# A change to a kernel

A Trainium2 kernel in Tile. Each change is traced through the code before it is run; then its result is given, and at the end why.

## The inputs

From the reference program:

~~~python
D_MODEL = 1024
BATCH = 1
SEQ = 1024
DEPTH = 1
NSA_HEADS = 8
NSA_KV_HEADS = 2
NSA_HEAD_DIM = 64
NSA_GROUP = NSA_HEADS // NSA_KV_HEADS
NSA_WIDTH = NSA_HEADS * NSA_HEAD_DIM
CMP_BLOCK = 32
CMP_STRIDE = 16
SLC_BLOCK = 64
SLC_TOPK = 16
WINDOW = 512
Q_BLOCK = 128
FORCE_SCORE = 1e4
NEG_INF = -1e30
RWKV_HEADS = 8
RWKV_HEAD_DIM = 64
RWKV_WIDTH = RWKV_HEADS * RWKV_HEAD_DIM
DECAY_RANK = 64
ICLR_RANK = 64
VRES_RANK = 32
GATE_RANK = 128
LNX_EPS = 1e-5 * RWKV_HEAD_DIM
D_FF = 2816
CONV_WIDTH = 3
EPS = 1e-6
NSA_Q_COLS = NSA_WIDTH
NSA_KV_COLS = NSA_KV_HEADS * NSA_HEAD_DIM
NSA_GATE_COLS = NSA_HEADS * 3
RWKV_SPLITS = (RWKV_WIDTH, RWKV_WIDTH, RWKV_WIDTH, DECAY_RANK, ICLR_RANK, GATE_RANK)
RWKV_COLS = sum(RWKV_SPLITS)
MERGE_COLS = 2 * D_MODEL
IN_SPLITS = (NSA_Q_COLS, NSA_KV_COLS, NSA_KV_COLS, NSA_KV_COLS, NSA_KV_COLS, NSA_KV_COLS, NSA_KV_COLS, NSA_GATE_COLS, RWKV_COLS, MERGE_COLS)
IN_COLS = sum(IN_SPLITS)
kernel_name = 'nsa_rwkv7_gated_hybrid'
~~~

The reference program's inputs, by name, type and shape:

~~~text
x: float32 [1, 1024, 1024]
norm_mix: float32 [1, 1024]
norm_ffn: float32 [1, 1024]
w_in: float32 [1, 1024, 5144]
qk_gain: float32 [1, 4, 64]
cmp_pe: float32 [1, 2, 32, 64]
cmp_w1: float32 [1, 2, 32, 64, 64]
cmp_w2: float32 [1, 2, 64, 64]
rwkv_mu: float32 [1, 1792]
rwkv_w0: float32 [1, 512]
rwkv_w_up: float32 [1, 64, 512]
rwkv_a0: float32 [1, 512]
rwkv_a_up: float32 [1, 64, 512]
rwkv_g_up: float32 [1, 128, 512]
rwkv_k_k: float32 [1, 512]
rwkv_k_a: float32 [1, 512]
rwkv_r_k: float32 [1, 8, 64]
rwkv_ln_w: float32 [1, 512]
rwkv_ln_b: float32 [1, 512]
vres_v0: float32 [0, 512]
vres_v1: float32 [0, 512, 32]
vres_v2: float32 [0, 32, 512]
proj_nsa: float32 [1, 512, 1024]
proj_rwkv: float32 [1, 512, 1024]
w_out: float32 [1, 1024, 1024]
ffn_up: float32 [1, 1024, 5632]
ffn_conv: float32 [1, 3, 5632]
ffn_down: float32 [1, 2816, 1024]
~~~

## The kernel

This version passes the check below. Parts that the changes do not touch are left out, as marked.

~~~python
from contextlib import ExitStack
import numpy as np
import concourse.bass as bass
import concourse.tile as tile
from concourse import mybir
F32 = mybir.dt.float32
FR = mybir.dt.float32r
F16 = mybir.dt.float16
BF = mybir.dt.bfloat16
AF = mybir.ActivationFunctionType
ALU = mybir.AluOpType
AX = mybir.AxisListType
PSUM = bass.MemoryType.PSUM
DRAM = bass.MemoryType.DRAM
S = 1024
EPS = 1e-6
LNX_EPS = 1e-5 * 64
NEG = -1e30
RATE1 = 1.0
RSH = 22000
RL = (3, 4)
LOL = (0, 0, 0, 0)
HF = 1
T0 = 0
FT0 = ("PP", "MM")
RATE2 = 0.15
NB2, NB4 = 4, 2
SP1 = 3
LB = dict(zk=2, lw=2)
KB = dict(AR=3, GRB=3, X=2, UV=3, BK=2, GA=2, bonus=3)
SOLV = 1
ENG = dict(kk="V", kh="G", ka="G", e1="G", t1="V", c3="V", b1="V", b0="V", yc="V", uv="V", wt="A", tz="G", w1="A", w2="A")
WTAG = "B"
FST = None
RBANK = {"P": [0, 1]}
PF1, PF2, UW, BOFF = 10000, 10000, 300, 500
SOLP = ()
LAG = 1
NMF = 8
PHM = 3
PHA = ()
NZS = 3
KY = (0, 1, 0, 0, 0)
OTAG = "A"
RTAG = "M"
VPA = 3
VPB = 1
VAT = (0, 0, 1)
PKT = "MM"
QPOS = (1, 1)
MARK = (3, 1, 2, 0)
NPOOL = ()
YE = 3
# ... lines 54 to 59 stand in the diff
NE = 6
WV = (3, 99, 1)
WK = (0, 200)
LV = 20
NEW = 4
TSTEPS = [(0, 0), (0, 1), (1, 1), (2, 2), (2, 3), (3, 3)]
PFD = 3
DSEQ = "nnsnsnsn"
GD = 6
GT = 7
GE = 6
GV = 0
HL = 2
FO = (12, 13, "L", 0, "L", 8, "L", 4, "L")
LY = (3,)
KL = 2
NK = (4, 5, 6, 7, 0, 1, 2, 3)
XT = ("hhi_6", "hlo_5", "hlo_6", "hlo_7")
HT = ("hhi_4", "hlo_4", "hhi_5", "hhi_0", "hhi_7", "hlo_0", "hhi_1", "hlo_1", "hhi_2", "hlo_2", "hhi_3", "hlo_3", "hhi_6",
      "hlo_5", "hlo_6", "hlo_7")
CW = -0.5 * float(np.exp(-0.5))
LN2 = 0.6931471805599453
PAR = {}
_n = 0
for _k, _c in (("norm_mix", 8), ("norm_ffn", 8), ("gain", 4), ("mu", 14), ("w0", 4), ("a0", 4), ("k_k", 4),
               ("k_a", 4), ("r_k", 4), ("ln_w", 4), ("ln_b", 4), ("conv", 132), ("sel", 3)):
    PAR[_k] = (_n, _c)
    _n += _c
NPAR = _n
CST = {}
_n = 0
for _k, _c in (("ident", 128), ("blk", 128), ("mdT", 128), ("meT", 128), ("md", 128), ("me", 128),
               ("mcT", 1024), ("mc", 512), ("gm", 128), ("i64", 64)):
    CST[_k] = (_n, _c)
    _n += _c
NCST = _n
NMB = CST["gm"][0]
def _cols(a):
    return np.ascontiguousarray(a.reshape(-1, 128).T)
def layout(inp):
    f = np.float32
    d = {}
# ... lines 102 to 139 left out
    d["cw2"] = np.ascontiguousarray(inp["cmp_w2"][0])
    p = ar(128)
    blk = (p[:, None] // 64 == p[None, :] // 64).astype(f)
    key, tok = p[:, None], p[None, :]
    mdT = np.where(key > tok, NEG, 0.0)
    meT = np.where(key <= tok, NEG, 0.0)
    n64 = ar(64)
    mcT = np.where(16 * p[:, None] + 31 > ar(S)[None, :], NEG, 0.0)
    mc = mcT[:64].T.reshape(8, 128, 64).transpose(1, 0, 2).reshape(128, 512)
    s64, t64 = p[:, None] % 64, n64[None, :]
    gm = np.concatenate([s64 < t64, s64 <= t64], 1)
    i64 = s64 == t64
    c = {"gm": gm, "i64": i64, "ident": np.eye(128), "blk": blk, "mdT": mdT, "meT": meT, "md": mdT.T, "me": meT.T, "mcT": mcT, "mc": mc}
    d["cst"] = np.ascontiguousarray(np.concatenate([c[k] for k in CST], 1).astype(f))
    return d
def build(tc, D, dbg=None, upto=99):
    nc = tc.nc
    V, A, G, T = nc.vector, nc.scalar, nc.gpsimd, nc.tensor
    dbg = dbg or {}
    def load(t, src):
        return nc.sync.dma_start(t, src)
    with ExitStack() as ctx:
        def pool(name, bufs=1, space=None, stack=ctx, **kw):
            if space is not None:
                kw["space"] = space
            return stack.enter_context(tc.tile_pool(name=name, bufs=bufs, **kw))
        cp = pool("cst")
        pp = pool("ps", 1, PSUM)
        wp = pool("w")
        dr = pool("dram", 1, DRAM)
        cst_f = cp.tile([128, 256], F32, name="cst_f")
        load(cst_f, D["cst"][:, 0:256])
        ident, blk = cst_f[:, 0:128], cst_f[:, 128:256]
        par = cp.tile([128, NPAR], F32, name="par")
        load(par, D["par"])
        def P(name, j=0):
            o = PAR[name][0]
            return par[:, o + j:o + j + 1]
        ones = cp.tile([128, 128], F32, name="ones")
        G.memset(ones, 1.0)
        lnw = cp.tile([128, 1], F32, name="lnw")
        A.preload_act_table_set("natural_log_exp_and_others")
        A.activation(lnw, ones[:, 0:1], AF.Ln)
# ... lines 183 to 192 stand in the diff
            b.append(b.pop(0))
            return pp.tile([128, 512], F32, name="ps" + tag, tag=f"bank{b[-1]}", bufs=1)
        def ktiles(p, name):
            return [p.tile([128, 512], FR, name=f"{name}_{k}", tag=f"{name}_{k}") for k in range(8)]
        hst = [ExitStack(), ExitStack()]
        hhi, hlo = [None, None], [None, None]
        for h in (1, 0):
            hp = pool(f"h{h}", 1, stack=hst[h])
            hhi[h], hlo[h] = ktiles(hp, "hhi"), ktiles(hp, "hlo")
            if h == 1:
                FP = {"h": hp, "f": pool("fill", 1, stack=hst[1])}
            else:
                pst = ExitStack()
                prep = pool("pre", 1, stack=pst, side="right")
        H = [slice(0, 512), slice(512, 1024)]
        def rstd_of(h, pss, rstd):
            A.activation(rstd[:, H[h]], pss, AF.Ln, bias=epst[:, 0:1], scale=1.0 / 1024)
            A.activation(rstd[:, H[h]], rstd[:, H[h]], AF.Exp, scale=-0.5)
        def ks_(t, k):
            return t[k] if isinstance(t, list) else t[:, k]
        def normed(h, xs, gname, rstd, hi, lo, tmp):
            for k in range(8):
                hf = tmp.tile([128, 512], F32, name="hf", bufs=3)
                V.scalar_tensor_tensor(hf, xs[k][:, H[h]], P(gname, k), rstd[:, H[h]], op0=ALU.mult, op1=ALU.mult)
                A.activation(ks_(hi[h], k), hf, AF.Copy)
                (G if k in NPOOL else V).tensor_sub(ks_(lo[h], k), hf, ks_(hi[h], k).bitcast(F32))
        lastw = [None]
        wk = [0]
        def wload(src, nk, pool_=None):
            t_ = pool_ or wp
            n = nk if pool_ else 8
            hi = t_.tile([128, n, 128], FR, name="whi", bufs=2)
            lo = t_.tile([128, n, 128], FR, name="wlo", bufs=2)
            raw = t_.tile([128, n, 128], F32, name="wraw", bufs=2)[:, :nk]
            lastw[0] = load(raw, src).ins
            A.activation(hi[:, :nk], raw, AF.Copy)
            wk[0] += 1
            (V if WK[0] <= wk[0] < WK[1] else G).tensor_sub(lo[:, :nk], raw, hi[:, :nk].bitcast(F32))
            return hi, lo
        lastm = [None]
        def mm3(ps, whi, wlo, xhi, xlo, nk, first=0):
            n = 0
# ... lines 235 to 240 left out
        def mm3s(prods, xhi, xlo, nk, lol=0, ko=None, kl=0):
            for k in range(nk if lol else 0):
                for ps_, w_ in prods:
                    for a in (0, 1):
                        T.matmul(ps_, w_[a][:, k], ks_(xhi, k), start=(k == 0 and a == 0), stop=False)
                        yield
            for k in range(nk if lol else 0):
                for ps_, w_ in prods:
                    T.matmul(ps_, w_[0][:, k], ks_(xlo, k), start=False, stop=(k == nk - 1))
# ... lines 250 to 252 left out
            for ps2, kk in [(prods, ks[:cut_])] + [([p_], ks[cut_:]) for p_ in prods]:
                for k in kk:
                    for a, b in ((0, xhi), (0, xlo), (1, xhi)):
                        for ps_, w_ in ps2:
                            T.matmul(ps_, w_[a][:, k], ks_(b, k), start=(k == ks[0] and a == 0 and b is xhi),
                                     stop=(k == ks[-1] and a == 1))
                            yield
        def run(g):
            if g is not None:
                for _ in g:
                    pass
        def passes(src, xhi, xlo, nk, evac, halves=(0, 1), tag="P"):
            hi, lo = src if isinstance(src, tuple) else wload(src, nk)
            for h in halves:
                pj = ps(tag)
                yield from mm3(pj, hi, lo, xhi[h], xlo[h], nk)
                evac(h, pj)
        def project(*a, **kw):
            run(passes(*a, **kw))
        onsa_d = dr.tile([4, 128, S], F32, name="onsa_d")
        orw_d = [dr.tile([4, 128, 512], F32, name=f"orw_d{h}") for h in range(2)]
        sg_d = dr.tile([16, 128, S], F32, name="sg_d")
        z_d = dr.tile([14, 128, S], F32, name="z_d")
        lw_d = dr.tile([4, 128, S], F32, name="lw_d")
        al_d = dr.tile([4, 128, S], F32, name="al_d")
        ar_d = dr.tile([8, 128, 2, 512], F32, name="ar_d")
        bk_d = dr.tile([8, 128, 4, 4, 64], F32, name="bk_d")
        ad_d = dr.tile([128, 8, 256], F32, name="ad_d")
        rk_d = dr.tile([4, 128, S], F32, name="rk_d")
        np_d = [dr.tile([8, 128, 512], F32, name=f"np_d{h}") for h in range(2)]
        x2_d = [dr.tile([8, 128, 512], F32, name=f"x2_d{h}") for h in range(2)]
        th_d = [dr.tile([22, 128, 512], F32, name=f"th_d{h}") for h in range(2)]
        cvl = cp.tile([128, NE, 2, 2], F32, name="cvl")
        km_d = dr.tile([4, 128, S], F32, name="km_d")
        gt_d = dr.tile([4, 128, S], F32, name="gt_d")
        pd = cp.tile([128, 30], F32, name="pd")
        o = PAR["mu"][0]
        V.tensor_scalar(pd[:, 0:14], par[:, o:o + 14], -1.0, 1.0, op0=ALU.mult, op1=ALU.add)
        o = PAR["w0"][0]
        V.tensor_scalar(pd[:, 14:22], par[:, o:o + 8], 0.5, None, op0=ALU.mult)
        o = PAR["k_a"][0]
        V.tensor_scalar(pd[:, 22:26], par[:, o:o + 4], 0.5, None, op0=ALU.mult)
# ... lines 295 to 301 stand in the diff
        Vs = ap_.tile([128, 8, 2, 130], F16, name="Vs")
        Vw = ap_.tile([128, 8, 2, 130], F16, name="Vw")
        Vc = ap_.tile([128, 1, 2, 130], F16, name="Vc")
        G.memset(Vs[:, :, :, 64:65], 1.0)
        G.memset(Vw[:, :, :, 64:65], 1.0)
        G.memset(Vc, 0.0)
        G.memset(Vc[:, :, :, 64:65], 1.0)
        gat = ap_.tile([128, 8, 24], F32, name="gat")
        with ExitStack() as st:
            xp = pool("x", 1, stack=st)
            W01 = []
            xs = [xp.tile([128, S], F32, name=f"x{k}") for k in range(8)]
            for h in range(2):
                for k in range(8):
                    load(xs[k][:, H[h]], D["xT"][k][:, H[h]])
                W01.append(wload(D["w_t"][h], 8))
            rstd = xp.tile([128, S], F32, name="rstd")
            for h in range(2):
                pss = ps("M")
                for k in range(8):
                    sq = xp.tile([128, 512], F32, name="sq", bufs=3)
                    A.activation(sq, xs[k][:, H[h]], AF.Square)
                    T.matmul(pss, ones, sq, start=(k == 0), stop=(k == 7))
                rstd_of(h, pss, rstd)
                normed(h, xs, "norm_mix", rstd, hhi, hlo, xp)
        kr = [0]
        def ktile(x):
            kr[0] += x == "s"
            t_ = {"s": ("t1", "cum"), "r": ("e2", "BK"), "n": ("km", "kk")}[x][kr[0] % 2]
            return prep.tile([128, 512], F32, name="k" + x, tag=t_, bufs=1)
        def qtile(x):
            return AQ["p"].tile([128, 512], F32, name="q" + x, tag={"s": "nsq", "n": "nsq", "r": "nrs"}[x], bufs=2)
        def rms64(px, n, gcol, out, mk):
            sq = mk("s")
            A.activation(sq[:, :n], px, AF.Square)
            pss = ps(RTAG)
            T.matmul(pss[:, :n], blk, sq[:, :n], start=True, stop=True)
            rs = mk("r")
            A.activation(rs[:, :n], pss[:, :n], AF.Ln, bias=epst[:, 0:1], scale=1.0 / 64)
            A.activation(rs[:, :n], rs[:, :n], AF.Exp, scale=-0.5)
            V.scalar_tensor_tensor(out, px, gcol, rs[:, :n], op0=ALU.mult, op1=ALU.mult)
        WT = D["w_t"]
        kst1, kst2 = {}, {}
        for nm, n in (("s", S), ("w", S), ("c", 128)):
            for g in range(2):
                kst1[nm, g] = ap_.tile([128, n], F16, name=f"k1{nm}{g}")
                kst2[nm, g] = ap_.tile([128, n], F16, name=f"k2{nm}{g}")
        def kstack(nm, br, kh, kl):
            n = kh.shape[1]
            so = PAR["sel"][0] + br
            for g in range(2):
                own = slice(64 * g, 64 * g + 64)
                oth = slice(64 - 64 * g, 128 - 64 * g)
                nc.sync.dma_start(kst1[nm, g][own], kh[own])
                nc.sync.dma_start(kst1[nm, g][oth], kl[own])
                nc.sync.dma_start(kst2[nm, g][own], kh[own])
                V.tensor_copy(kst2[nm, g][oth], par[oth, so:so + 1].to_broadcast([64, n]))
        AQ, pms = {}, []
        def kphase():
            tmp = AQ["k"]
            cl4 = [prep.tile([128, 512], F32, name=f"cl{i}", tag=t_) for i, t_ in enumerate(("km", "kk", "t1", "cum"))]
            n_ = NMB - 256
# ... lines 364 to 370 stand in the diff
                   for kv, tg_ in enumerate((("zk", "lw"), ("zr", "al")))]
            cw2 = tmp.tile([128, 2, 128], F32, name="cw2")
            pe = tmp.tile([128, 2, 16], F32, name="pe")
            load(pe, D["pe"])
            G.memset(cw2, 0.0)
            for g in range(2):
                for kv in range(2):
                    load(cw2[64 * g:64 * g + 64, kv, 64 * g:64 * g + 64], D["cw2"][kv])
            for kv in range(2):
                for j in range(2):
                    load(cw1[kv][j], D["cw1"][kv][:, 8 * j:8 * j + 8])
            kcn = tmp.tile([128, 128], F32, name="kcn")
            G.memset(kcn, 0.0)
            hids = []
            for kv in range(2):
                for g in range(2):
                    for j in range(2):
                        G.tensor_copy(zp[g][:, :, 65 * j:65 * j + 1], pe[:, kv, 8 * j:8 * j + 8][:, :, None])
                def ev(h, pj):
                    for g in range(2):
                        for r in range(2):
                            dst = zp[g][64 * r:64 * r + 64, :, 1 + 32 * h:33 + 32 * h]
                            src = pj[64 * g:64 * g + 64].rearrange("p (n l r) -> p l n r", l=8, r=2)[:, :, :, r]
                            if r == g:
                                A.activation(dst, src, AF.Copy)
                            else:
                                V.tensor_copy(dst, src)
                project(W01[kv], hhi, hlo, 8, ev, tag="PB"[kv])
                yield KY[kv]
                ph = ps("A")
                for l in range(16):
                    j, c = divmod(l, 8)
                    for g in range(2):
                        T.matmul(ph[64 * g:64 * g + 64, j:j + 64], cw1[kv][j][:, c], zp[g][:, c, 2 * j:2 * j + 64],
                                 start=(l == 0), stop=(l == 15), skip_group_check=True)
                cb_ = tmp.tile([128, 1], F32, name="cvb", bufs=2)
                A.activation(cb_, ph[:, 0:1], AF.Copy)
                V.tensor_add(cb_, cb_, ph[:, 64:65])
                hid = tmp.tile([128, 63], F32, name="hid", bufs=2)
                V.tensor_scalar(hid, ph[:, 1:64], cb_, None, op0=ALU.add)
                th = tmp.tile([128, 63], F32, name="th")
                A.activation(th, hid, AF.Exp, scale=-1.0)
                V.tensor_scalar(th, th, 1.0, None, op0=ALU.add)
                V.reciprocal(th, th)
                V.tensor_mul(hid, th, hid)
                hids.append(hid)
            for kv, hid in enumerate(hids):
                if kv == 0:
# ... lines 419 to 421 left out
                    kch = tmp.tile([128, 128], F16, name="kch")
                    kcl = tmp.tile([128, 128], F16, name="kcl")
# ... lines 424 to 432 left out
            for nm, br, wi, gi in (("s", 0, 2, 2), ("w", 1, 3, 3)):
                if br:
                    qproj(0, "A", ktile)
                kh = tmp.tile([128, S], F16, name="kh")
                kl = tmp.tile([128, S], F16, name="kl")
# ... lines 438 to 442 left out
                project(WT[wi], hhi, hlo, 8, ev, tag="PB"[br])
                kstack(nm, br, kh, kl)
                yield KY[2 + br]
        def vnat():
# ... lines 447 to 467 left out
            V.tensor_scalar(gat, gat, 1.0, None, op0=ALU.add)
# ... lines 469 to 471 left out
        def qproj(i, tag="P", mk=None):
            mk = mk or qtile
            qh = AQ["q"].tile([128, S], F16, name="qh", bufs=2)
            ql = AQ["q"].tile([128, S], F16, name="ql", bufs=2)
            def ev(h, pj):
                qn = mk("n")
                rms64(pj, 512, P("gain", 0), qn, mk)
# ... lines 479 to 481 left out
                V.tensor_sub(ql[:, H[h]], qn, qh[:, H[h]])
            project(WT[4 + i], hhi, hlo, 8, ev, tag=tag)
            qpair[i] = (qh, ql)
        def attention():
            AQ["q"] = pool("attq", 1, stack=ast, side="right")
            for i in range(2):
                m = AQ["q"].tile([128, 8, 128], F16, name=f"Mt{i}")
                G.memset(m, 0.0)
                Mt.append(m)
            kst = ExitStack()
            AQ["k"] = pool("ktmp", 1, stack=kst, side="right")
            yield from kphase()
            yield KY[4]
            for i in range(4):
                qh, ql = qpair.pop(i)
                for g in range(2):
                    head = 4 * g + i
                    own = slice(64 * g, 64 * g + 64)
                    oth = slice(64 - 64 * g, 128 - 64 * g)
                    qd = AQ["q"].tile([128, S], F16, name="qd", bufs=3)
                    q2 = AQ["q"].tile([128, S], F16, name="q2", bufs=3)
                    nc.sync.dma_start(qd[own], qh[own])
                    nc.sync.dma_start(qd[oth], qh[own])
                    nc.sync.dma_start(q2[own], ql[own])
                    if (g, 0) == QPOS and i < 3:
                        qproj(i + 1)
                    mp = AQ["q"].tile([128, 2, 3, 8], F32, name="mp", bufs=2)
                    G.memset(mp[:, 1], -3.0e38)
                    for br, nm in ((0, "s"), (1, "w")):
                        for t in range(8):
                            lo_ = 0 if br == 0 else max(0, t - 4)
                            nb = t + 1 - lo_
                            tk = slice(t * 128, t * 128 + 128)
                            for x, b0 in enumerate(range(0, nb, 4)):
                                b1 = min(nb, b0 + 4)
                                extra = []
                                if b1 == nb:
                                    extra.append((nb - 1, "md"))
                                if br == 1 and t >= 4 and b0 == 0:
                                    extra.append((0, "me"))
                                pm = ps("M")
                                pmi = T.matmul(pm[:, 0:(b1 - b0) * 128], qd[:, tk],
                                         kst1[nm, g][:, (lo_ + b0) * 128:(lo_ + b1) * 128],
# ... lines 525 to 531 stand in the diff
                            vnat()
                            kst.close()
                            AQ["p"] = pool("attp", 1, stack=ast, side="right")
                        yield 0.4
                    if (g, 1) == QPOS and i < 3:
                        qproj(i + 1)
                    pm = ps("M")
# ... lines 539 to 545 stand in the diff
                    V.tensor_scalar(mx, mx, -4.0e6, -1.0 / 64, op0=ALU.max, op1=ALU.mult)
                    M = Mt[(2 * i + g) % 2]
                    mo = oth.start
                    V.tensor_copy(M[:, :, mo:mo + 3], mx.rearrange("p b t -> p t b"))
                    V.tensor_sub(M[:, :, mo + 3:mo + 6], mx.rearrange("p b t -> p t b"), M[:, :, mo:mo + 3])
                    for h in range(2):
                        pm = ps("M")
                        for t in range(4):
                            T.matmul(pm[:, t * 128:t * 128 + 128], M[:, 4 * h + t], identh, start=(t == 0),
                                     stop=(t == 3), skip_group_check=True)
                        A.activation(q2[oth, H[h]], pm[oth], AF.Copy)
                    if g == 0:
                        onat = AQ["p"].tile([128, 8, 128], F32, name="onat", bufs=2)
                    for br, nm in ((0, "s"), (1, "w"), (2, "c")):
                        vt = (Vs, Vw, Vc)[br]
                        nkey = 128
                        for h in range(2):
                            po = ps("B")
                            pov = po[:, 0:260].rearrange("p (t c) -> p t c", c=65)
                            first = True
                            kbs = range(1) if br == 2 else range(0 if br == 0 else max(0, 4 * h - 4), 4 * h + 4)
                            for kb in kbs:
                                t0 = 4 * h if br == 2 else max(kb, 4 * h)
                                t1 = 4 * h + 4 if br != 1 else min(kb + 5, 4 * h + 4)
                                ks = slice(kb * 128, kb * 128 + nkey)
                                b0 = 4 * h
                                rg = slice((t0 - b0) * 128, (t1 - b0) * 128)
                                tg = slice(t0 * 128, t1 * 128)
# ... lines 574 to 580 stand in the diff
                                        extra.append((slice((kb + 4 - b0) * 128, (kb + 5 - b0) * 128), C("meT")))
                                pa = ps("A")
                                ins = T.matmul(pa[0:nkey, rg], kst1[nm, g][:, ks], qd[:, tg], start=True, stop=False)
# ... lines 584 to 590 stand in the diff
                                pl = AQ["p"].tile([128, 512], F16, name="pl", bufs=3)
# ... lines 592 to 597 stand in the diff
                                             start=first, stop=False, skip_group_check=True)
                                    first = False
                                    T.matmul(pov[:, t, 0:64], ph[0:nkey, tk], vt[0:nkey, kb, g, 65:129],
                                             start=False, stop=False, skip_group_check=True)
                                    T.matmul(pov[:, t, :], pl[0:nkey, tk], vt[0:nkey, kb, g, 0:65],
                                             start=False, stop=True, skip_group_check=True)
                            cf = AQ["p"].tile([128, 4], F32, name="cf", bufs=3)
                            gi = (head * 3) + (1, 2, 0)[br]
                            V.scalar_tensor_tensor(cf, pov[:, :, 64], 1e-30, gat[:, 4 * h:4 * h + 4, gi],
                                                   op0=ALU.max, op1=ALU.mult)
                            V.reciprocal(cf, cf)
                            dst = onat[:, 4 * h:4 * h + 4, 64 * g:64 * g + 64]
                            cbr = cf[:, :, None].to_broadcast([128, 4, 64])
                            if br == 0:
                                V.tensor_tensor(dst, pov[:, :, 0:64], cbr, op=ALU.mult)
                            else:
                                ot = AQ["p"].tile([128, 4, 64], F32, name="ot", bufs=2)
                                V.tensor_tensor(ot, pov[:, :, 0:64], cbr, op=ALU.mult)
                                G.tensor_add(dst, dst, ot)
                            yield (0.6, 0.6, 0.15)[br]
                for h in range(2):
                    pt = ps(OTAG)
                    for t in range(4):
                        T.transpose(pt[:, t * 128:t * 128 + 128], onat[:, 4 * h + t], ident)
                    oT = AQ["p"].tile([128, 512], F32, name="oT", bufs=1)
                    A.activation(oT, pt, AF.Copy)
                    nc.sync.dma_start(onsa_d[i][:, H[h]], oT)
                    if "oT" in dbg:
                        nc.sync.dma_start(dbg["oT"][i][:, H[h]], oT)
        def zproj(gi):
            last = FP["f"].tile([128, 1], F32, name="zlast", bufs=2)
            def ev(h, pj):
                z = FP["f"].tile([128, 512], F32, name="zs", bufs=NZS)
                A.activation(z, pj, AF.Copy, scale=pd[:, gi:gi + 1])
                V.scalar_tensor_tensor(z[:, 1:512], pj[:, 0:511], P("mu", gi), z[:, 1:512],
                                       op0=ALU.mult, op1=ALU.add)
                if h == 0:
                    A.activation(last, pj[:, 511:512], AF.Copy)
                else:
                    V.scalar_tensor_tensor(z[:, 0:1], last, P("mu", gi), z[:, 0:1], op0=ALU.mult, op1=ALU.add)
                nc.sync.dma_start(z_d[gi][:, H[h]], z)
            yield from passes(WT[8 + gi], hhi, hlo, 8, ev)
# ... lines 640 to 645 left out
        kb_ = cp.tile([128, 1], F32, name="kbias")
        G.memset(kb_, 15.0 * LN2)
        rmask = prep.tile([128, 8, 64], BF, name="rmask")
        G.memset(rmask, 1.0)
        G.memset(rmask[:, :, 0:1], 0.0)
        sc_all = cp.tile([128, 8, 3, 4], F32, name="sc_all")
# ... lines 652 to 664 left out
        def nproj(*ms):
# ... lines 666 to 674 left out
            for h in range(2):
# ... lines 676 to 678 left out
                for m in ms:
                    V.scalar_tensor_tensor(sg[m, h], sg[m, h], 1.0, pj[m], op0=ALU.add, op1=ALU.mult)
# ... lines 681 to 697 left out
        def gated(ms, h, hi, lo, s1, yt, pool_=None):
            ws, pj = [], []
            for m, s_ in zip(ms, s1):
                ws.append(wload(D["p_rwkv"][m], 4, pool_))
# ... lines 702 to 704 left out
                pj.append(ps("PB"[h]))
            with tc.issue_after(ob["wl"]) if h and ms[0] >= GD else ExitStack():
                yield from mm3s(list(zip(pj, ws)), hi, lo, 4, LOL[1]) if len(ms) > 1 else mm3(pj[0], *ws[0], hi, lo, 4)
            for p_, s_, y_ in zip(pj, s1, yt):
                with tc.issue_after(ob["nl"]) if h and ms[0] >= GE else ExitStack():
                    V.scalar_tensor_tensor(s_, s_, 1.0, p_, op0=ALU.add, op1=ALU.mult)
# ... lines 711 to 713 left out
        def ysplit(m):
# ... lines 715 to 720 left out
            ob.setdefault("yh", []).append(hi)
            ob.setdefault("yl", []).append(lo)
# ... lines 723 to 732 left out
        def wout0(m):
# ... lines 734 to 738 left out
            V.scalar_tensor_tensor(xr, pj, 0.5, xr, op0=ALU.mult, op1=ALU.add)
            nc.sync.dma_start(x2_d[0][m], xr)
            ob.setdefault("xr", []).append(xr)
# ... lines 742 to 750 left out
        def norm0():
# ... lines 752 to 761 left out
            for n, k in enumerate(NK):
# ... lines 763 to 772 left out
                los.append(V.tensor_sub(lo[k], t, hi[k].bitcast(F32)).ins)
# ... lines 774 to 776 left out
        def ffn0(i, tags="PP", gate=None, evac=None):
            uv, us, ws, pjs = [], [], [], []
            for o in range(2):
                us.append(FP["f"].tile([128, 512], F32, name="fu", bufs=3))
                ws.append(wload(D["f_up"][22 * o + i], 8))
                pjs.append(ps(tags[o]))
# ... lines 783 to 793 left out
            V.scalar_tensor_tensor(th, th, 1.0, uv[0], op0=ALU.add, op1=ALU.mult)
            V.scalar_tensor_tensor(th, th, 0.5, uv[1], op0=ALU.mult, op1=ALU.mult)
            nc.sync.dma_start(th_d[0][i], th)
        def evict(i, o, pj, u, evac):
            ci = 22 * o + i
            with tc.issue_after(evac) if evac is not None else ExitStack():
                A.activation(u, pj, AF.Copy, scale=P("conv", 88 + ci))
                A.activation(cvl[:, i, o], pj[:, 510:512], AF.Copy)
                for d in (1, 2):
                    V.scalar_tensor_tensor(u[:, d:512], pj[:, 0:512 - d], P("conv", 44 * (2 - d) + ci), u[:, d:512],
                                           op0=ALU.mult, op1=ALU.add)
# ... lines 805 to 814 left out
        def prelude(j, h):
# ... lines 816 to 822 left out
            kk, t1, cum, e2 = (tl(n_) for n_ in ("kk", "t1", "cum", "e2"))
            G.tensor_scalar(kk, zk, P("k_k", j), 0.0, op0=ALU.mult, op1=ALU.add)
            A.activation(t1, kk, AF.Square)
            V.tensor_tensor_scan(cum, rmask.rearrange("p c s -> p (c s)"), lw, 0.0, op0=ALU.mult, op1=ALU.add)
# ... lines 827 to 842 left out
            E("t1").tensor_mul(zr, zr, km)
            nc.sync.dma_start(rk_d[j][:, H[h]], zr)
            BK = prep.tile([128, 4, 4, 64], F32, name="BK", bufs=1)
# ... lines 846 to 848 left out
            T.matmul(pk, blk, t1, start=True, stop=True)
            V.tensor_scalar(t1, pk, 1e-24, None, op0=ALU.max)
            A.activation(t1, t1, AF.Ln, scale=float(2.0 ** 30))
            A.activation(t1, t1, AF.Exp, scale=-0.5, bias=kb_)
            E("kk").tensor_mul(kk, kk, t1)
# ... lines 854 to 856 left out
            E("b0").tensor_tensor(BK[:, :, 0:4:3, :], c2(al), c2(cum), op=ALU.mult)
# ... lines 858 to 875 left out
        def loraproj():
# ... lines 877 to 884 left out
            whi = [pt("lhi0", "t1"), pt("lhi1", "cum"), FP["f"].tile([128, 512], FR, name="lhi2", tag="yx")]
# ... lines 886 to 893 left out
            for h in range(2):
# ... lines 895 to 900 left out
                for q in range(3):
                    x = xs_[q]
                    t = FP["f"].tile([128, 512], F32, name="lx", tag="fu", bufs=3)
                    if q == 2:
                        load(t, z_d[13][:, H[h]])
                        A.activation(t, t, AF.Tanh, scale=0.5)
                        V.tensor_scalar(t, t, 0.5, 0.5, op0=ALU.mult, op1=ALU.add)
# ... lines 908 to 918 left out
                for j in range(4):
                    jc = slice(j * 128, j * 128 + 128)
                    for q in range(3):
# ... lines 922 to 932 left out
                        else:
# ... lines 934 to 936 left out
                            if q == 1:
                                t2 = FP["f"].tile([128, 512], F32, name="zs", bufs=NZS)
                                G.tensor_scalar(t2, t, pd[:, 22 + j:23 + j], pd[:, 26 + j:27 + j], op0=ALU.mult,
                                                op1=ALU.add)
                                nc.sync.dma_start(km_d[j][:, H[h]], t2)
                            G.tensor_scalar(t, t, c_, c_, op0=ALU.mult, op1=ALU.add)
# ... lines 943 to 1005 left out
        banks["C"] = banks["B"]
# ... lines 1007 to 1018 left out
        for j in range(4):
            G.tensor_scalar(blkr[:, j], blk, P("r_k", j), 0.0, op0=ALU.mult, op1=ALU.add)
# ... lines 1021 to 1035 left out
        def tr4(tag, fn):
            pt = ps(tag)
            for p in range(4):
                T.transpose(pt[:, p * 128:p * 128 + 128], fn(p), ident)
            return pt
        loaded = {}
        def prefetch(n):
            AR = nm("AR", (128, 2, 512), KB["AR"])
            BK = nm("BK", (128, 4, 4, 64), KB["BK"])
            t1, zv = nm("t1"), nm("zv")
# ... lines 1046 to 1048 left out
            load(j4(t1), jts(rk_d, n))
            loaded[n] = AR, BK, t1, zv
        solved = {}
        def solve(k):
# ... lines 1053 to 1062 left out
            for s_ in range(31):
                w_, r_ = 31 - s_, s_ + 1
                tv = tp[:, 0:r_ * w_].rearrange("p (r w) -> p r w", w=w_)
                V.tensor_tensor(tv, TT[:, 0:r_, s_:s_ + 1].to_broadcast([128, r_, w_]),
                                AT[:, s_:s_ + 1, s_ + 1:32].to_broadcast([128, r_, w_]), op=ALU.mult)
                V.tensor_tensor(TT[:, 0:r_, s_ + 1:32], TT[:, 0:r_, s_ + 1:32], tv, op=ALU.add)
# ... lines 1069 to 1073 left out
        def front(n):
            U = {"n": n, "sc": sc_all[:, n]}
            AR, BK, t1, zv = loaded.pop(n)
# ... lines 1077 to 1081 left out
            for p2 in range(2):
# ... lines 1083 to 1091 left out
                for hd in range(2):
                    pv = pg[hd].rearrange("p (u o c) -> p u o c", u=2, o=2)
                    for g_, dst in ((0, GA), (1, GR)):
                        mk = gmask[:, 64 * g_:64 * g_ + 64][:, None, None, :].to_broadcast([128, 2, 2, 64])
                        d_, s_ = dst[:, 2 * p2:2 * p2 + 2, hd], pv[:, :, :, 64 * g_:64 * g_ + 64]
                        if ENG.get("gm%d" % g_, "V") == "V":
                            V.tensor_tensor(d_, s_, mk, op=ALU.mult)
                        else:
                            A.activation(d_, s_, AF.Copy)
                            G.tensor_tensor(d_, d_, mk, op=ALU.mult)
# ... lines 1102 to 1134 left out
            for j in range(4):
                jc = slice(128 * j, 128 * j + 128)
                T.matmul(pb[:, jc], blkr[:, j], t1[:, jc], start=True, stop=True)
# ... lines 1138 to 1142 left out
        def back(U):
            n, sc = U["n"], U["sc"]
            AR, GRB, X, UV, GA = (U[k] for k in ("AR", "GRB", "X", "UV", "GA"))
# ... lines 1146 to 1149 left out
            def once(*key):
                r = key not in st_
                st_.add(key)
# ... lines 1153 to 1173 left out
            pa = [ps("A"), ps("A")]
            for u in range(8):
                for o in range(2):
                    T.matmul(pa[u // 4][B64[o], (u % 4) * 128:(u % 4) * 128 + 128], Td[B64[o], u], X[B64[o], u],
                             start=True, stop=True)
            Wt = b2((128, 8, 64), "Wt")
            for i in range(2):
                pv = pa[i].rearrange("p (u c) -> p u c", c=128)
# ... lines 1182 to 1188 left out
            for p in range(4):
                for hd in range(2):
                    for o in range(2):
                        br, u = B64[o], 2 * p + hd
                        T.matmul(pq[o][B64[hd], p * 128:p * 128 + 128], Wt[br, u], GRB[br, p, hd, o],
                                 start=True, stop=True)
            for o in range(2):
                cs = slice(o, 8, 2)
                pv = pq[o].rearrange("p (c x) -> p c x", x=128)
                V.tensor_tensor(QE[:, cs, 64:128], pv[:, :, 64:128], i64[:, None, :].to_broadcast([128, 4, 64]),
                                op=ALU.add)
                V.tensor_tensor(QE[:, cs, 0:64], pv[:, :, 0:64], c64(AR[:, 1])[:, cs], op=ALU.add)
# ... lines 1201 to 1203 left out
            for o in range(2):
                for p in range(4):
                    for hd in range(2):
                        T.matmul(pS[o][B64[hd], p * 64:p * 64 + 64], GRB[:, p, hd, o, 64:128],
                                 UV[o][:, 2 * p + hd], start=once("S", o, hd), stop=(o == 0 and n == 0),
                                 skip_group_check=True)
# ... lines 1210 to 1214 left out
            for o in range(2):
                if o or n:
                    for p in range(4):
                        for hd in range(2):
                            T.matmul(pS[o][B64[hd], p * 64:p * 64 + 64], QE[B64[hd], 2 * p + o, 64:128],
                                     St[B64[hd], o, p], start=False, stop=True, skip_group_check=True)
# ... lines 1221 to 1225 left out
            for hd in range(2):
                pY = ps("C")
                for c in range(8):
                    p, o = divmod(c, 2)
                    T.matmul(pY[B64[o], p * 64:p * 64 + 64], GRB[:, p, hd, o, 0:64], UV[o][:, 2 * p + hd],
                             start=once("Y", hd, o), stop=(o == 0 and n == 0), skip_group_check=True)
                for c in range(8):
                    p, o = divmod(c, 2)
                    if o or n:
                        T.matmul(pY[B64[o], p * 64:p * 64 + 64], QE[B64[hd], c, 0:64], St[B64[hd], o, p],
                                 start=False, stop=True, skip_group_check=True)
# ... lines 1237 to 1250 left out
            pt = tr4("C", lambda p: yc[:, p * 128:p * 128 + 128])
# ... lines 1252 to 1340 left out
        with ExitStack() as st:
# ... lines 1342 to 1344 left out
            for m in range(8):
                def ev(h, pj):
                    V.scalar_tensor_tensor(x2[m], pj, 0.5, x2[m], op0=ALU.mult, op1=ALU.add)
# ... lines 1348 to 1357 left out
            for k in range(8):
                hf = tf("T4%s%d" % ("hl"[k // 4], k % 4)).tile([128, 512], F32, name=f"hf{k}", tag="T4%s%d" % ("hl"[k // 4], k % 4)) if HF else tp_.tile([128, 512], F32, name="hf", bufs=4)
                h2f.append(hf)
# ... lines 1361 to 1373 left out
        def taps(u, o, i, h, pj, prev):
            ci = 22 * o + i
            a_ = A.activation(u, pj, AF.Copy, scale=P("conv", 88 + ci))
            for d in (1, 2):
                cw_ = P("conv", 44 * (2 - d) + ci)
                V.scalar_tensor_tensor(u[:, d:512], pj[:, 0:512 - d], cw_, u[:, d:512], op0=ALU.mult, op1=ALU.add)
                if h:
                    V.scalar_tensor_tensor(u[:, 0:d], prev(d), cw_, u[:, 0:d], op0=ALU.mult, op1=ALU.add)
            return a_.ins
        def silu(i, h, ua, ub):
# ... lines 1384 to 1386 left out
            V.scalar_tensor_tensor(th, th, 1.0, ua, op0=ALU.add, op1=ALU.mult)
# ... lines 1388 to 1394 left out
        def tprep(k):
# ... lines 1396 to 1411 left out
            t1 = diff(1, f12, summed(0, k), "fu")
            yield
            split(3, t3)
            split(1, t1)
            t2 = diff(2, f22, t1, "fu")
# ... lines 1417 to 1428 left out
        def split8(raw, ph, pl, th, tl, ks=slice(0, 8), e=None, **kw):
            e = e or G
            hi = ph.tile([128, 8, 128], FR, name=th, **kw)
            lo = pl.tile([128, 8, 128], FR, name=tl, **kw)
# ... lines 1433 to 1461 left out
        for i in range(NE):
# ... lines 1463 to 1470 left out
            for o in range(2):
                n = 2 * i + o + PFD
                if n < 2 * NE:
                    wq.append(wslot(D["f_up"][22 * (n % 2) + n // 2]))
# ... lines 1475 to 1480 left out
                us.append(u)
# ... lines 1482 to 1488 left out
        def prod(bank, w, o_, xs_, start):
            n = 0
            for k, wi, xi in [(k, 0, x_) for k in range(4) for x_ in (0, 1)] + [(k, 1, 0) for k in range(4)]:
                T.matmul(bank, w[wi][:, o_ + k], xs_[k][xi], start=start and n == 0, stop=n == 11,
                         skip_group_check=True)
# ... lines 1494 to 1509 left out
        for i in range(NE, 22):
            g_ = prep_up(i + 1) if i < 21 else iter([None] * 4)
            pa, pb, pc, pd_ = ps("P"), ps("M"), ps("A"), ps("B")
            prod(pa, w["a"], 0, b11, True)
            p1 = tmp("p1", "zs", NZS)
            A.activation(p1, pa, AF.Copy)
# ... lines 1516 to 1518 left out
            prod(pa, w["a"], 4, b21, False)
# ... lines 1520 to 1527 left out
            taps(u[0][0], 0, i, 0, pa, None)
# ... lines 1529 to 1531 left out
            taps(u[0][1], 0, i, 1, pc, lambda d: pa[:, 512 - d:512])
# ... lines 1533 to 1549 left out
        def flush(keep=0):
            while len(todo) > keep:
                todo.pop(0)()
        def pset(n):
            r = []
            for _ in range(n):
# ... lines 1556 to 1558 left out
                r.append([tf(t).tile([128, 512], FR, name="hh" + t[2], tag=t) for t in tags])
# ... lines 1560 to 1569 left out
        def plain(i0):
            hd_, wd_ = [], []
            for i in (i0, i0 + 1):
# ... lines 1573 to 1578 left out
                hd_.append(hs)
                w = slot()
                cut(w, wraw(D["f_dn"][i]), V if i >= LV else G)
                wd_.append(w)
# ... lines 1583 to 1599 left out
        def combined(i0, first, last):
            B, W = [], []
            for kp in range(2):
                bt = []
                for x in range(2):
                    i = i0 + 2 * x + kp
                    for h in range(2):
                        t = hp2.tile([128, 512], F32, name="thq", tag=f"{('h2hi', 'h2lo')[x]}_{4 + 2 * kp + h}")
                        load(t, th_d[h][i])
                        bt.append(t)
                B.append(bt)
            for kp in range(2):
                W.append([wraw(D["f_dn"][i0 + 2 * x + kp]) for x in range(2)])
# ... lines 1613 to 1618 left out
            def sums(n_):
                for kp in range(2):
# ... lines 1621 to 1625 left out
                    def wsum(kp=kp):
# ... lines 1627 to 1630 left out
                        elif n_ == 1:
                            V.tensor_sub(u, ss[kp][0], w1[:, lo4])
                        elif n_ == 2:
# ... lines 1634 to 1694 left out
        def merge(part):
            for j in range(4):
                a_, b_, d_, e_ = (sacc[n_, j] for n_ in "abde")
# ... lines 1698 to 1704 left out
                def m3(b_=b_, e_=e_):
                    V.tensor_add(b_, b_, e_)
                def m4(j=j, b_=b_, d_=d_, e_=e_):
                    V.tensor_add(acc[j, 1], acc[j, 1], b_)
                    G.tensor_add(d_, d_, e_)
# ... lines 1710 to 1712 left out
        for c in DSEQ:
            if c == "n":
                seq.append(plain(i0))
                i0 += 2
            else:
                seq.append(combined(i0, "s" not in DSEQ[:len(seq)], "s" not in DSEQ[len(seq) + 1:]))
# ... lines 1719 to 1725 left out
        for n in range(len(seq)):
# ... lines 1727 to 1731 left out
            elif DSEQ[n] == "n":
# ... lines 1733 to 1753 left out
~~~

## The check

Each version is built for the chip and then run in the instruction-level simulator with its race detector on. The run must end, and the outputs must be finite and agree with the reference within bounds. A version can fail by a data race, a semaphore race, a deadlock, NaN or inf, wrong values, a read of memory that it has not written, or a refusal by the build. The simulator fills memory that was never written with NaN and refuses most reads of bytes that still belong to an earlier tile. Tile gives a tile its slot at its first write; tiles of one tag take their slots in the order in which the code first writes them, while other ready work may be reordered; a deadlock over slots is found when the kernel is built. The race detector takes semaphore waits and drains, with what follows from them, as order. Queue order serves between TensorE's matmuls and transposes, except in the row-tile case below; on another engine it does not order a compute instruction's write after an earlier compute instruction's read, whatever the distance. It also counts as data races, when nothing orders them, two engines on one PSUM bank and 32-partition quadrant, reads included; two matmuls from different row tiles of one tiling mode into one bank and quadrant; and two Pool instructions in which different Q7 cores both read or both write the same 16 partitions, the cores being counted from each operand's start partition. A wait on an engine's compute instruction covers its earlier compute instructions. Most reads of SBUF or PSUM bytes last written under another tensor's name are refused, padding included.

## Change 1, to the kernel above

~~~diff
--- before.py
+++ after.py
@@ -54,6 +54,8 @@
 DPS = (12, 6, 6, 6, 6, 9, 12, 12, 12)
 DI = 40
 KT = 5
+SEL = 1
+TTR = 0
 GAPS = (1, 1, 3)
 SVP = 20000
 SVI = 1
@@ -183,10 +185,10 @@
         epst = cp.tile([128, 2], F32, name="epst")
         G.memset(epst[:, 0:1], EPS)
         G.memset(epst[:, 1:2], LNX_EPS)
-        identb = cp.tile([128, 128], BF, name="identb")
-        V.tensor_copy(identb, ident)
         identh = cp.tile([128, 128], F16, name="identh")
         V.tensor_copy(identh, ident)
+        identm = cp.tile([128, 128], F16, name="identm")
+        V.tensor_scalar(identm, ident, 60000.0, None, op0=ALU.mult)
         banks = {"P": [0, 1], "M": [2, 3], "A": [4, 5], "B": [6, 7]}
         def ps(tag):
             b = banks[tag]
@@ -295,7 +297,7 @@
         V.tensor_scalar(pd[:, 26:30], par[:, o:o + 4], -0.5, 1.0, op0=ALU.mult, op1=ALU.add)
         ast = ExitStack()
         ap_ = pool("att", 1, stack=ast, side="right")
-        cb = ap_.tile([128, NMB - 256], BF, name="cb")
+        cb = ap_.tile([128, NMB - 256], F16, name="cb")
         def C(name):
             o, n = CST[name]
             return cb[:, o - 256:o - 256 + n]
@@ -364,7 +366,7 @@
             for i in range(4):
                 w_ = min(512, n_ - 512 * i)
                 load(cl4[i][:, :w_], D["cst"][:, 256 + 512 * i:256 + 512 * i + w_])
-                G.tensor_scalar(cb[:, 512 * i:512 * i + w_], cl4[i][:, :w_], 1.0, 0.0, op0=ALU.mult, op1=ALU.add)
+                G.tensor_scalar(cb[:, 512 * i:512 * i + w_], cl4[i][:, :w_], 6.0e-26, 0.0, op0=ALU.mult, op1=ALU.add)
             z = tmp.tile([128, 2240], F32, name="zp", tag="wnl")
             zp = [z[:, 528 * g:528 * g + 528].rearrange("p (l n) -> p l n", n=66) for g in range(2)]
             cw1 = [[prep.tile([128, 8, 64], F32, name=f"cw1{kv}{j}", tag=t_) for j, t_ in enumerate(tg_)]
@@ -525,7 +527,7 @@
                                          start=True, stop=not extra)
                                 pms.append(pmi.ins)
                                 for j, (b, mk) in enumerate(extra):
-                                    T.matmul(pm[:, (b - b0) * 128:(b - b0) * 128 + 128], identb, C(mk),
+                                    T.matmul(pm[:, (b - b0) * 128:(b - b0) * 128 + 128], identm, C(mk),
                                              start=False, stop=(j == len(extra) - 1))
                                 V.reduce_max(mp[:, x, br, t:t + 1], pm[:, 0:(b1 - b0) * 128], axis=AX.X)
                         if (i, g, br) == VAT:
@@ -539,7 +541,7 @@
                     for t in range(8):
                         T.matmul(pm[:, t * 64:t * 64 + 64], qd[:, t * 128:t * 128 + 128], kst1["c", g][:, 0:64],
                                  start=(t == 0), stop=False, skip_group_check=True)
-                    T.matmul(pm, identb, C("mc"), start=False, stop=True, skip_group_check=True)
+                    T.matmul(pm, identm, C("mc"), start=False, stop=True, skip_group_check=True)
                     V.reduce_max(mp[:, 0, 2, :], pm.rearrange("p (t n) -> p t n", n=64), axis=AX.X)
                     mx = AQ["q"].tile([128, 3, 8], F32, name="mx", bufs=2)
                     V.tensor_max(mx, mp[:, 0], mp[:, 1])
@@ -574,7 +576,7 @@
                                 extra = []
                                 if br == 2:
                                     extra.append((rg, C("mcT")[:, tg]))
-                                else:
+                                elif not SEL:
                                     if t0 == kb:
                                         extra.append((slice((kb - b0) * 128, (kb - b0 + 1) * 128), C("mdT")))
                                     if br == 1 and t1 == kb + 5:
@@ -584,7 +586,7 @@
                                 mark.setdefault((i, g, br, h), ins.ins)
                                 T.matmul(pa[0:nkey, rg], kst2[nm, g][:, ks], q2[:, tg], start=False, stop=not extra)
                                 for j, (er, mk) in enumerate(extra):
-                                    T.matmul(pa[0:nkey, er], identb[0:nkey, 0:nkey], mk, start=False,
+                                    T.matmul(pa[0:nkey, er], identm[0:nkey, 0:nkey], mk, start=False,
                                              stop=(j == len(extra) - 1))
                                 pf = AQ["p"].tile([128, 512], F32, name="pf", bufs=3)
                                 ph = AQ["p"].tile([128, 512], F16, name="ph", bufs=3)
@@ -592,6 +594,16 @@
                                 A.activation(ph[0:nkey, rg], pa[0:nkey, rg], AF.Exp, scale=0.125)
                                 A.activation(pf[0:nkey, rg], pa[0:nkey, rg], AF.Exp, scale=0.125)
                                 V.tensor_sub(pl[0:nkey, rg], pf[0:nkey, rg], ph[0:nkey, rg])
+                                keep = []
+                                if SEL and br < 2 and t0 == kb:
+                                    keep.append((kb, 1, 0))
+                                if SEL and br == 1 and t1 == kb + 5:
+                                    keep.append((kb + 4, -1, -1))
+                                for e_ in (ph, pl):
+                                    for b, sg_, of in keep:
+                                        bk_ = e_[:, (b - b0) * 128:(b - b0) * 128 + 128]
+                                        G.affine_select(bk_, bk_, pattern=[[sg_, 128]], base=of, channel_multiplier=-sg_,
+                                                        compare_op=ALU.is_ge, fill=0.0)
                                 for t in range(t0 - b0, t1 - b0):
                                     tk = slice(t * 128, t * 128 + 128)
                                     T.matmul(pov[:, t, :], ph[0:nkey, tk], vt[0:nkey, kb, g, 0:65],
~~~

### Trace

1. The hunks, in order.
   - Constants `SEL = 1`, `TTR = 0`.
   - In pool `cst`, the bf16 tile `identb` goes and the fp16 tile `identm` = 60000 · `ident`, [128,128], comes.
   - `cb` [128, `NMB - 256`] turns from bf16 to fp16.
   - The fill of `cb` scales by 6.0e-26 instead of 1.0.
   - Score-max matmul into `pm` (banks 2, 3): stationary `identm` instead of `identb`.
   - Compressed score-max matmul: the same swap.
   - In the attention loop `elif not SEL` drops the diagonal and window mask matmuls into `pa` (banks 4, 5) for `br` 0 and 1.
   - The remaining mask matmul uses `identm`.
   - New `G.affine_select` in place on 128-column blocks of `ph` and `pl` (tags `ph`, `pl`, SBUF, fp16).

2. `identm`: `V.tensor_scalar(identm, ident, 60000.0, None, op0=ALU.mult)`. Does 60000 fit fp16? The largest finite value is 65504, and the spacing near 60000 is 32; 60000 = 32 · 1875, so it is exact. The source is `cst_f[:, 0:128]`, loaded by `load(cst_f, ...)` before it. The one-scalar form with `None` also appears on `pd`. Size is 256 bytes per partition, as `identb` had.

3. `cb` contents. `CST` puts ident at 0, blk at 128, mdT 256, meT 384, md 512, me 640, mcT 768, mc 1792, gm 2304. So `NMB` is 2304 and `cb` has 2048 columns, holding masks only. Entries are 0 or -1e30. The fill gives -1e30 · 6.0e-26 = -6e4 in fp32, a normal number times a normal number; fp16 rounds it to -60000, finite. Zeros stay 0. The loop's four trips of 512 columns cover 0 to 2047. Bytes per partition stay 4096. `gm` and `i64` lie outside `cb`, so scaling does not reach them through it.

4. Does the mask still dominate? Each masked element receives 60000 · (-60000) = -3.6e9; off-diagonal terms are 0 · (-60000) = 0, with no inf to make NaN. TensorE accumulates in fp32 PSUM, and unmasked elements get exactly 0 added. In `V.reduce_max`, -3.6e9 loses to any true score. For a row with no valid compressed key, the clamp `V.tensor_scalar(mx, mx, -4.0e6, -1.0 / 64, op0=ALU.max, op1=ALU.mult)` still yields 62500, since -3.6e9 is below -4.0e6; 62500 fits fp16 `M`. Could the later shift cancel the mask? By the clamp's scale, a row shifts by at most about 4e6, against 3.6e9; times 0.125 the exponent remains about -4.5e8, and `Exp` gives 0. The compressed denominators then go through `op0=ALU.max` with 1e-30 as before. This suspicion closes on those numbers.

5. Operand types: `pm` takes `qd`/`kst1` (fp16), then `identm`/`C(mk)` (both fp16). `pa` likewise. Output is F32 PSUM in every case. Partition ranges are 0 to 127, as `nkey = 128`, so no row tile changes.

6. Removed mask matmuls, `br` 0 and 1: `extra` is empty, so the `kst2` matmul carries `stop=not extra` = True and closes the group. The first matmul retains `start=True` over `rg`. The `Exp` reads of `pa` depend on these matmuls by tile access, which Tile tracks. A removed matmul takes no hand-written wait with it: `mark` takes the earlier `ins`, and `pms` the score-max `pmi`.

7. Which masks must `affine_select` reproduce? `mdT` masks key > tok; `meT` masks key <= tok.
   - Diagonal, `(kb, 1, 0)`: the expression is 0 - p + t, kept when >= 0, so tok >= key is kept.
   - Window, `(kb + 4, -1, -1)`: the expression is -1 + p - t, kept when >= 0, so key > tok is kept.
   Both are the complements of the old masks, with partition = key and column = token, as in `pa`. The equality cases fit too.

8. Run the blocks. `br`=0, `h`=0, `kb`=0: `t0`=0, `t1`=4, `rg` 0:512, block 0:128. `kb`=3: `t0`=3, `rg` 384:512, block 384:512. `br`=0, `h`=1, `kb`=2: `t0`=4, no entry, correctly all past. `kb`=7: `t0`=7, block 384:512. `br`=1, `h`=1, `kb`=0: `t0`=4, `t1`=5, `rg` 0:128, entry `kb + 4`=4, block 0:128. `kb`=3: `t1`=8, block 384:512 within `rg` 0:512. `kb`=4: `t0`=4, `t1`=8, not 9, diagonal only, block 0:128. `br`=1, `h`=0: `t1` = 4 at most and `kb + 5` is at least 5, so diagonal only. Every block lies inside `rg`, written by `Exp` into `ph` and by `tensor_sub` into `pl` just above. No unwritten column is read.

9. Are unmasked future scores harmful before the select? `pf` and `ph` now hold exp(0.125 · (score - allowed maximum)), where a future score may exceed that maximum. fp16 becomes inf above an exponent of about 11.09. `rms64` normalises q and k per head, so with gains near 1 the vectors have length about 8, scaled scores are bounded by 8 in size, and the difference by 16. Thus overflow is conceivable only for nearly opposite alignments; ordinary scaled scores of order 1 give differences of several units, e^7 being about 1100. The gains' values are not printed. Even then the select replaces the entry by `fill=0.0` in both `ph` and `pl` rather than multiplying it, so an inf would not reach `pov`. Kept entries have the same score and maximum as before. `pf` is read by `tensor_sub` alone.

10. Ordering of the new Pool instructions. `V.tensor_sub` reads `ph` before the Pool write of `ph`; the select of `pl` follows its VectorE write; the PV matmuls read both afterwards. These are tile accesses traced in program order, so Tile emits the semaphore waits for each edge. In place, each Q7 core reads and writes its own 16 partitions, since both operands start at partition 0; `G.tensor_add(dst, dst, ot)` next to it also starts at 0. The Trainium skill's stale-read hazard needs a Pool instruction to read partitions that a different core wrote, which does not occur here.

11. Legality: Pool cannot touch PSUM, and `ph` and `pl` are SBUF tiles. `AQ["p"].tile([128, 512], F16` gives 2-byte operands starting at multiples of 256 bytes. The Trainium skill does not say more on `affine_select`; its pattern has one dimension of 128, matching `bk_`.

12. Slots: `ph`, `pl`, `pf` keep `bufs=3` and their first writes keep their order; the selects only lengthen lifetimes until the same PV matmuls. They depend on earlier work alone, so they add no cycle. Any use of `identb` in left-out lines cannot be settled here; all printed ones are replaced.

13. No printed line yields a fault. The riskiest new access is the in-place select on `ph`, between the `tensor_sub` read and the PV matmuls; the dependences on `bk_` close it, and `fill=0.0` closes the values. Residual risk lies in fp16 overflow before the select and in the builder's view of `affine_select`. The forecast is a pass.

Verdict before the run: it passes the check (chance of passing: 86 in 100).

### Result

The version produced NaN or inf.

~~~text
NonfiniteError: dt.float32@psA_1320_set:[[512, 128], [1, 512]]_acted has 2 nonfinite elements, 0.0030517578125%
~~~

## Trying a fix

Step 9 found an overflow at this `Exp`, but a later select cannot excuse it. The message's 128 x 512 activation on psA_1320 is `Exp` of `pa`; its 2 nonfinite elements are likely unmasked scores above the kept maximum. Both `keep` blocks must be bounded before `Exp`.

~~~diff
--- before.py
+++ after.py
@@ -589,4 +589,12 @@
                                     T.matmul(pa[0:nkey, er], identm[0:nkey, 0:nkey], mk, start=False,
                                              stop=(j == len(extra) - 1))
+                                keep = []
+                                if SEL and br < 2 and t0 == kb:
+                                    keep.append((kb, 1, 0))
+                                if SEL and br == 1 and t1 == kb + 5:
+                                    keep.append((kb + 4, -1, -1))
+                                for b, sg_, of in keep:
+                                    pk_ = pa[:, (b - b0) * 128:(b - b0) * 128 + 128]
+                                    V.tensor_scalar(pk_, pk_, 80.0, None, op0=ALU.min)
                                 pf = AQ["p"].tile([128, 512], F32, name="pf", bufs=3)
                                 ph = AQ["p"].tile([128, 512], F16, name="ph", bufs=3)
@@ -595,9 +603,4 @@
                                 A.activation(pf[0:nkey, rg], pa[0:nkey, rg], AF.Exp, scale=0.125)
                                 V.tensor_sub(pl[0:nkey, rg], pf[0:nkey, rg], ph[0:nkey, rg])
-                                keep = []
-                                if SEL and br < 2 and t0 == kb:
-                                    keep.append((kb, 1, 0))
-                                if SEL and br == 1 and t1 == kb + 5:
-                                    keep.append((kb + 4, -1, -1))
                                 for e_ in (ph, pl):
                                     for b, sg_, of in keep:
~~~

After the cap the exponent is at most 10 in every block with a mask, so `Exp` gives about 22026, below 65504. Kept scores lie near or below 0 after the shift, so the cap of 80 leaves them alone. The clamp writes fp32 in PSUM, and Tile orders it between the matmuls and `Exp`. No tile or slot is added. A second fault hidden in the Pool selects remains the main risk. Chance of passing: 86 in 100.

The patched version passed the check.

The pass confirms that bounding the scores before `Exp` cures the fault while the Pool selects stay; the patched version was not run on a chip. No run separates the diagonal clamps from the window clamps, or `ph` from `pf`. The message labels `psA_1320` as float32 and does not name the output tile. The price is a VectorE pass between the matmuls and `Exp` in each clamped block.

## Why change 1 failed

A bound taken over allowed keys holds for allowed keys only. `V.reduce_max` takes the maximum from a masked `pm`, so the shift says nothing about a masked key in `pa`. Before the change the mask matmuls into `pa` drove those entries so low that `Exp` gave 0; `elif not SEL` removed them for `br` 0 and 1. The check counts an inf in an activation's result, before any select runs.

On a chip the harm is unclear: `fill=0.0` would hide the inf if the instruction truly selects.

The trace in hindsight. Step 9 went wrong. It reached the right site, then closed with "Even then the select replaces the entry by `fill=0.0` in both `ph` and `pl` rather than multiplying it, so an inf would not reach `pov`". That answers whether the output is spoiled, while the check lists NaN or inf as a failure of its own, and the message shows it raised on an intermediate tensor.

The step also rested on "with gains near 1", though the gain values are not printed, and called overflow merely conceivable. Its own bound of 16 already exceeded 11.09.

Step 13 kept "fp16 overflow before the select" as residual risk, yet named the in-place select as riskiest and forecast a pass. The patched version passes with those selects unchanged. The arithmetic of steps 2 to 4 and the block trips of step 8 hold.

To carry over. When a mask moves from before an Exp to after it, bound the unmasked exponents against the output dtype (about 11.09 for fp16), since a check for nonfinite values meets the inf before any later select replaces it.
